# Start of the kernel: spreading the input RMS-norm gain over partitions with TensorE, and the PSUM layout and engine order of the token-transpose prologue

A Trainium2 kernel in raw Bass, reviewed for correctness before it was run.

## The reference

~~~python
import jax, jax.numpy as jnp
from jax import lax
import numpy as np
D_MODEL = 1024
BATCH = 1
SEQ = 512
DEPTH = 1
N_META = 16
N_HEADS = 16
HEAD_DIM = 64
D_ATTN = N_HEADS * HEAD_DIM
D_CONV = D_MODEL
CONV_WIDTH = 31
D_FF = 4 * D_MODEL
Q_BLOCK = 128
RMS_EPS = 1e-6
LN_EPS = 1e-5
PART_SIZES = [D_ATTN, D_ATTN, D_ATTN, N_HEADS, 2 * D_CONV, D_MODEL, D_MODEL]
PART_OFFSETS = [int(o) for o in np.cumsum([0] + PART_SIZES)]
N_IN = PART_OFFSETS[-1]
kernel_name = "fox_conformer_parallel_gated_hybrid"
def rms_norm(x, g):
    xf = x.astype(jnp.float32)
    y = xf * lax.rsqrt(jnp.mean(xf * xf, axis=-1, keepdims=True) + RMS_EPS)
    return (y * g.astype(jnp.float32)).astype(x.dtype)
def layer_norm(x, g, b):
    xf = x.astype(jnp.float32)
    mu = jnp.mean(xf, axis=-1, keepdims=True)
    xc = xf - mu
    var = jnp.mean(xc * xc, axis=-1, keepdims=True)
    y = xc * lax.rsqrt(var + LN_EPS) * g.astype(jnp.float32) + b.astype(jnp.float32)
    return y.astype(x.dtype)
def forgetting_attention(q, k, v, fg_logit):
    T = q.shape[1]
    scale = HEAD_DIM ** -0.5
    log_f = jax.nn.log_sigmoid(fg_logit.astype(jnp.float32))
    cum = jnp.transpose(jnp.cumsum(log_f, axis=1), (0, 2, 1))
    starts = [0] + list(range(N_META, T, Q_BLOCK))
    ends = starts[1:] + [T]
    outs = []
    for q0, q1 in zip(starts, ends):
        s = jnp.einsum('bqhd,bkhd->bhqk', q[:, q0:q1], k[:, :q1]).astype(jnp.float32) * scale
        s = s + cum[:, :, q0:q1, None] - cum[:, :, None, :q1]
        causal = jnp.arange(q0, q1)[:, None] >= jnp.arange(q1)[None, :]
        s = jnp.where(causal, s, -jnp.inf)
        p = jax.nn.softmax(s, axis=-1).astype(v.dtype)
        outs.append(jnp.einsum('bhqk,bkhd->bqhd', p, v[:, :q1]))
    return jnp.concatenate(outs, axis=1)
def causal_depthwise_conv(u, w, b):
    C = u.shape[-1]
    y = lax.conv_general_dilated(
        u, w[:, None, :].astype(u.dtype), window_strides=(1,),
        padding=((CONV_WIDTH - 1, 0),), dimension_numbers=('NWC', 'WIO', 'NWC'),
        feature_group_count=C)
    return y + b.astype(u.dtype)
def setup_inputs(seed: int = 0) -> dict:
    key = jax.random.key(seed)
    ks = jax.random.split(key, 20)
    nrm = lambda k, shape, fan_in: jax.random.normal(k, shape, jnp.float32) * (fan_in ** -0.5)
    gain = lambda k, shape: 1.0 + 0.02 * jax.random.normal(k, shape, jnp.float32)
    small = lambda k, shape: 0.02 * jax.random.normal(k, shape, jnp.float32)
    return {
        "x": jax.random.normal(ks[0], (BATCH, SEQ, D_MODEL), jnp.float32),
        "meta_tokens": jax.random.normal(ks[1], (N_META, D_MODEL), jnp.float32),
        "norm_mix_gain": gain(ks[2], (DEPTH, D_MODEL)),
        "w_in": nrm(ks[3], (DEPTH, D_MODEL, N_IN), D_MODEL),
        "b_forget": jax.random.uniform(ks[4], (DEPTH, N_HEADS), jnp.float32, 1.0, 6.0),
        "w_attn_out": nrm(ks[5], (DEPTH, D_ATTN, D_MODEL), D_ATTN),
        "b_glu": small(ks[6], (DEPTH, 2 * D_CONV)),
        "conv_dw_w": nrm(ks[7], (DEPTH, CONV_WIDTH, D_CONV), CONV_WIDTH),
        "conv_dw_b": small(ks[8], (DEPTH, D_CONV)),
        "conv_ln_gain": gain(ks[9], (DEPTH, D_CONV)),
        "conv_ln_bias": small(ks[10], (DEPTH, D_CONV)),
        "w_conv_out": nrm(ks[11], (DEPTH, D_CONV, D_MODEL), D_CONV),
        "b_conv_out": small(ks[12], (DEPTH, D_MODEL)),
        "w_out": nrm(ks[13], (DEPTH, D_MODEL, D_MODEL), D_MODEL),
        "norm_mlp_gain": gain(ks[14], (DEPTH, D_MODEL)),
        "w_mlp_up": nrm(ks[15], (DEPTH, D_MODEL, D_FF), D_MODEL),
        "w_mlp_down": nrm(ks[16], (DEPTH, D_FF, D_MODEL), D_FF),
        "final_norm_gain": gain(ks[17], (D_MODEL,)),
    }
def reference(x, meta_tokens, norm_mix_gain, w_in, b_forget, w_attn_out, b_glu,
              conv_dw_w, conv_dw_b, conv_ln_gain, conv_ln_bias, w_conv_out, b_conv_out,
              w_out, norm_mlp_gain, w_mlp_up, w_mlp_down, final_norm_gain):
    B = x.shape[0]
    meta = jnp.broadcast_to(meta_tokens[None].astype(x.dtype), (B, N_META, D_MODEL))
    h_res = jnp.concatenate([meta, x], axis=1)
    T = h_res.shape[1]
    o = PART_OFFSETS
    for l in range(DEPTH):
        hn = rms_norm(h_res, norm_mix_gain[l])
        w_l = w_in[l]
        part = lambda i: hn @ w_l[:, o[i]:o[i + 1]]
        q = part(0).reshape(B, T, N_HEADS, HEAD_DIM)
        k = part(1).reshape(B, T, N_HEADS, HEAD_DIM)
        v = part(2).reshape(B, T, N_HEADS, HEAD_DIM)
        fg = part(3) + b_forget[l]
        glu_in = part(4) + b_glu[l]
        gate_attn = jax.nn.sigmoid(part(5))
        gate_conv = jax.nn.sigmoid(part(6))
        a = forgetting_attention(q, k, v, fg).reshape(B, T, D_ATTN) @ w_attn_out[l]
        u = glu_in[..., :D_CONV] * jax.nn.sigmoid(glu_in[..., D_CONV:])
        c = causal_depthwise_conv(u, conv_dw_w[l], conv_dw_b[l])
        c = jax.nn.silu(layer_norm(c, conv_ln_gain[l], conv_ln_bias[l]))
        c = c @ w_conv_out[l] + b_conv_out[l]
        h_res = h_res + (gate_attn * a + gate_conv * c) @ w_out[l]
        hn = rms_norm(h_res, norm_mlp_gain[l])
        h_res = h_res + jnp.square(jax.nn.relu(hn @ w_mlp_up[l])) @ w_mlp_down[l]
    y = rms_norm(h_res, final_norm_gain)
    return y[:, N_META:]
_drawn_inputs = setup_inputs
def setup_inputs(seed=0):
    import zlib
    import numpy as np
    out = dict(_drawn_inputs(seed))
    spreads = {}
    factors = {'norm_mix_gain': 5.721,
     'b_glu': 7.921,
     'conv_dw_b': 14.712,
     'conv_ln_gain': 27.247,
     'conv_ln_bias': 27.649,
     'b_conv_out': 19.56,
     'norm_mlp_gain': 8.851,
     'final_norm_gain': 8.203}
    for name, (base, spread) in spreads.items():
        noise = np.random.default_rng([zlib.crc32(name.encode()), seed]).standard_normal(out[name].shape)
        drawn = base * np.exp(spread * noise) if base else spread * noise
        out[name] = __import__('jax').numpy.asarray(drawn.astype(out[name].dtype))
    for name, factor in factors.items():
        out[name] = (out[name] * factor).astype(out[name].dtype)
    return out
~~~

## The kernel before

This version passed the check below.

Parts that the change does not touch are left out, as marked.

~~~python
from contextlib import ExitStack
import concourse.bass as bass
from concourse import mybir
F32 = mybir.dt.float32
F32R = mybir.dt.float32r
ALU = mybir.AluOpType
ACT = mybir.ActivationFunctionType
AX_X = mybir.AxisListType.X
P = 128
D = 1024
KT = D // P
NT = 512
META = 16
T = NT + META
H = 16
HD = 64
PAIRS = H // 2
QT = NT // P
TAPS = 31
HALF = T // 2
FF = 4 * D
BLOCKS = FF // D
RMS_EPS = 1e-6
LN_EPS = 1e-5
MASKED = 1.0e30
O_Q, O_K, O_V, O_F = 0, D, 2 * D, 3 * D
O_GLU = O_F + H
O_GA = O_GLU + 2 * D
O_GC = O_GA + D
PAD = TAPS - 1 - META
UW = PAD + T
TAPS_FIRST = (10,) + (6,) * (KT - 1)
TAPS_EARLY = 12
TAPS_DONE = (13,) * (KT // 2) + (12,) * (KT // 2)
TAPS_FIRST_PAIR = (2, 3, 2, 2, 2, 2, 3, 2)
TAPS_STEP = {18: (3, 4, 1, 2, 1, 2, 3, 2), 19: (3, 4, 1, 2, 2, 2, 3, 2)}
# ... lines 37 to 43 left out
GLU_TAPS = [weave(second_taps(m - 1) if m else [], [(m, j) for j in range(TAPS_FIRST[m])]) for m in range(KT)]
MID_TAPS = weave(second_taps(KT - 1), [(m, TAPS_EARLY) for m in range(KT) if TAPS_DONE[m] > TAPS_EARLY])
LATE_TAPS = [weave(*([(m, j) for j in range(TAPS_DONE[m], TAPS)] for m in (m0, m0 + 1)))
             for m0 in range(0, KT, 2)]
CONV_AT = {mj: i + 1 for i, mj in enumerate([mj for part in (*GLU_TAPS, MID_TAPS, *LATE_TAPS) for mj in part])}
assert len(CONV_AT) == KT * TAPS
CENTRED_AT = {1: range(5), 2: (5, 6), 3: (7,)}
SQUARED_AT = {1: (0, 1, 2), 2: (3, 4), 3: (5, 6), 4: (7,)}
SUMMED_AFTER = {2: 0, 3: 1, 4: 2, 5: 3, 6: 4, 7: 5}
RAW = 4
SPLIT = 2
KT5 = QT + 1
VT = KT5 * P
SHORT_AT, LONG_AT = 0, 4 * P
FIRST_CELL = (0, 2, 0, 4)
CELLS = 9
N_F = 2
N_GLU = 1
N_PAIR = N_GLU + 2 * KT
N_GC = N_PAIR + 4 * PAIRS
N_AO = N_GC + KT
N_CO = N_AO + KT
N_WO = N_CO + KT
N_MLP = N_WO + KT
N_LAST = N_MLP + 2 * KT * (BLOCKS - 1)
N_ALL = N_MLP + 2 * KT * BLOCKS
DOWN_FROM = 3
LAST = [x for j in range(KT) for x in ([("up", j)] + ([("down", j - DOWN_FROM)] if DOWN_FROM <= j < KT - 1 else []))]
LAST += [("down", q) for q in range(KT - 1 - DOWN_FROM, KT)]
LAST_AT = {what: N_LAST + i for i, what in enumerate(LAST)}
assert len(LAST_AT) == 2 * KT
R_BGV = TAPS
R_BGS = TAPS + 1
R_CB = TAPS + 2
R_LG = TAPS + 3
R_LB = TAPS + 4
R_CO = TAPS + 5
R_G2 = TAPS + 6
NR = TAPS + 7
def build(nc, x, meta_tokens, norm_mix_gain, w_in, b_forget, w_attn_out, b_glu, conv_dw_w, conv_dw_b,
# ... lines 84 to 86 left out
    with ExitStack() as ctx:
        def sb(name, shape, dt=F32):
            return ctx.enter_context(nc.sbuf_tensor(name, shape, dt))
        def sem(name):
            return ctx.enter_context(nc.semaphore(name))
# ... lines 92 to 96 left out
        with ExitStack() as last_block:
            d_hi = last_block.enter_context(nc.sbuf_tensor("d_hi", [P, KT * NT], F32R))
# ... lines 99 to 102 left out
        with ExitStack() as pairs_only:
            k_a, k_b, q_a, q_b = (pairs_only.enter_context(nc.sbuf_tensor(name, [P, 2, 2, width], F32R))
                                  for name, width in (("k_a", T), ("k_b", T), ("q_a", NT), ("q_b", NT)))
            pt_hi, pt_lo = (pairs_only.enter_context(nc.sbuf_tensor(name, [P, CELLS * P], F32R))
                            for name in ("pt_hi", "pt_lo"))
            v_hl = pairs_only.enter_context(nc.sbuf_tensor("v_hl", [P, KT5, 2, P], F32R))
# ... lines 109 to 121 left out
        vT = sb("vT", [P, VT])
        ident = sb("ident", [P, P])
        with ExitStack() as last_block:
            d_lo = last_block.enter_context(nc.sbuf_tensor("d_lo", [P, KT * NT], F32R))
        u = sb("u", [P, KT * UW])
        mask = sb("mask", [P, T])
        prm = sb("prm", [P, KT * NR])
        ones = sb("ones", [P, 1])
        nmax = sb("nmax", [P, 8])
# ... lines 131 to 138 left out
        decay_dram = nc.dram_tensor("decay_dram", (2, H * T), F32R, kind="Internal").ap()
        pj = ctx.enter_context(nc.psum_tensor("pj", [P, 2, 1024], F32))
        pQ = ctx.enter_context(nc.psum_tensor("pQ", [P, 2048], F32))
        pS = pQ[:, 0:1024]
        pT6 = pQ[:, 1024:1536]
        pO7 = pQ[:, 1536:2048]
        pV = pj[:, :, :].rearrange("p a b -> p (a b)")[:, 512:512 + VT]
        x_tok = ga[:, :].rearrange("p (t d) -> p t d", d=D)
        xs_tok = cv[:, :].rearrange("p (t d) -> p t d", d=D)
        y_tok = x_tok
        x_again = xs_tok
        y_gain = xs_tok
        sq_sum = res[:, 0:NT]
        x_meta = pT[0:META, :, :].rearrange("p a b -> p (a b)")
        xs_meta = xs_meta_t[0:META, :]
        prow = u[0:NR, 0:D]
        gain_in = u[:, D:2 * D]
        gain_meta = u[0:META, 2 * D:3 * D]
        gain_bc = forget[:, :, :].rearrange("p a b -> p (a b)")[:, 0:D]
        f_e = forget[0:H, 0, 0:T]
        f_m = forget[0:H, 1, 0:T]
        f_l = forget[0:H, 2, 0:T]
        f_one = bc[0:H, :, :].rearrange("p a b -> p (a b)")[:, 0:T]
        dec_rows = tuple(part[0:H, 0:T] for part in (pt_hi, pt_lo))
        pads = prob[:, :].rearrange("p (a b) -> p a b", b=P)
        def scratch(i):
            return prob[:, i % 2 * NT:(i % 2 + 1) * NT]
        def probs(q, first=0, last=None):
            end = LONG_AT if q % 2 == 0 else LONG_AT + VT
            at = end - (q + 2) * P
            return prob[:, at + first:end if last is None else at + last]
        def turned(q):
            at = 1024 - (P if q == QT - 1 else 0)
            return pQ[:, at:at + (q + 2) * P]
        def cells(buf, q):
            return buf[:, FIRST_CELL[q] * P:(FIRST_CELL[q] + q + 2) * P]
        def count(k, it=None, per=0):
            return k if it is None else it * per + k
        def wait(eng, signal, k, it=None, per=0):
            if it is None and k <= 0:
                return
            assert k > 0
            eng.wait_ge(signal, count(k, it, per))
        def par(row, m):
            return prm[:, ds(m * NR + row, 1)]
        def feat(buf, m):
            return buf[:, ds(m * NT, NT)]
        def feat_in(buf, m):
            return buf[:, ds(m * NT, NT)]
        def conv_gate(m):
            return u[:, ds(m * UW, NT)]
        AT = 512 - HALF
        def prod(c, width=NT):
            if width == T:
                return pj[:, c % 2, AT:AT + T]
            return pj[:, 0, 0:NT] if c % 2 == 0 else pj[:, 1, 512:512 + NT]
        HW = D // 2
        down_hi = (d_hi[:, :], in_hi[:, 0:KT * HW])
        down_lo = (d_lo[:, :], in_lo[:, 0:KT * HW])
        def down_chunk(buf, q):
            at = q % (KT // 2) * P
            return buf[q // (KT // 2)].rearrange("p (k n) -> p k n", n=HW)[:, :, at:at + P]
        def raw_chunk(c):
            return raw[:, c % RAW, :].rearrange("p (k n) -> p k n", n=P)
        def y_psum(t, f):
            return (pQ if f == 0 else pj[:, :, :].rearrange("p a b -> p (a b)"))[:, t * HW:(t + 1) * HW]
        def y_half(buf, t, f):
            return buf[:, t, f * HW:(f + 1) * HW]
        def res_psum(t):
            return pQ[:, t % 2 * D:(t % 2 + 1) * D]
        def in_cols(buf, t):
            view = buf[:, :].rearrange("p (m t) -> p m t", t=T)
            return view[:, :, 0:META] if t == QT else view[:, :, META + t * P:META + (t + 1) * P]
        ORDER = (QT,) + tuple(range(QT))
        def in_psum(t):
            if t == QT:
                return pj[:, 1, 0:KT * META].rearrange("p (m t) -> p m t", t=META)
            return (pQ[:, 0:1024], pQ[:, 1024:2048])[t % 2].rearrange("p (m t) -> p m t", t=P)
        pPrm = pj[:, 1, 512:512 + KT * NR]
        w_f = w_hi[:, N_F % SPLIT, :].rearrange("p (k n) -> p k n", n=P)
        raw_f = raw[:, N_F % RAW, :].rearrange("p (k n) -> p k n", n=P)[:, :, 0:H]
        F_LO = 32
        def scores(q):
            nk = META + P * (q + 1)
            at = (512, 0, 512, AT)[q]
            return pS[:, at:at + nk]
        s_raw = [sem(f"s_raw{i}") for i in range(RAW)]
        s_hi = sem("s_hi")
        s_lo = sem("s_lo")
        s_mm = sem("s_mm")
        s_ev = sem("s_ev")
        s_vev = sem("s_vev")
        s_gev = sem("s_gev")
        s_qh = sem("s_qh")
        s_kh = sem("s_kh")
        s_dup = sem("s_dup")
        s_ql = sem("s_ql")
        s_kl = sem("s_kl")
        s_one2 = sem("s_one2")
        s_g1 = sem("s_g1")
        s_gm = sem("s_gm")
        s_again = sem("s_again")
        s_x = [sem(f"s_x{t}") for t in range(QT + 1)]
        s_par = sem("s_par")
        s_bf = sem("s_bf")
        s_const = sem("s_const")
        s_one = sem("s_one")
        s_pT = sem("s_pT")
        s_ss = sem("s_ss")
        s_sd = sem("s_sd")
        s_rstd = sem("s_rstd")
        s_xs = sem("s_xs")
        s_xT = sem("s_xT")
        s_inhi = sem("s_inhi")
# ... lines 253 to 259 left out
        s_pad = sem("s_pad")
        s_sig = sem("s_sig")
        s_u = sem("s_u")
        s_conv = sem("s_conv")
# ... lines 264 to 328 left out
        @block.sync
        def _(sp):
            def load(src, c, it=None, per=4):
                if it is not None or c >= RAW:
                    wait(sp, s_hi, c - RAW + 1, it, per)
                    wait(sp, s_lo, c - RAW + 1, it, per)
                sp.dma_start(raw[:, c % RAW, :].rearrange("p (k n) -> p k n", n=P), src).then_inc(s_raw[c % RAW], 16)
            def columns(w, col, rows=None):
                src = w[0][:, ds(col, P)] if rows is None else w[0][rows, ds(col, P)]
                return src.rearrange("(k p) n -> p k n", p=P)
            for t in range(QT):
                sp.dma_start(x_tok[:, t, :], x[0, t * P:(t + 1) * P, :]).then_inc(s_x[t], 16)
                if t == 0:
                    sp.dma_start(gain_in, norm_mix_gain[0].partition_broadcast(P)).then_inc(s_g1, 16)
                if t in (1, 3):
                    load(columns(w_in, O_GLU + (3 - t) // 2 * D), t // 2)
            load(columns(w_in, O_F), N_F)
            for c in range(2):
                load(columns(w_in, O_GLU + (1 - c) * D + P), N_GLU + 2 + c)
            with sp.Fori(0, KT // 2 - 1) as it:
                for c in range(4):
                    load(columns(w_in, it * (2 * P) + (O_GLU + (1 - c % 2) * D + (c // 2 + 2) * P)),
                         N_GLU + 4 + c, it)
            with sp.Fori(1, PAIRS + 1) as i:
                for c, o in enumerate((O_V, O_Q, O_K, O_GA)):
                    load(columns(w_in, i * P + (o - P)), N_PAIR - 4 + c, i)
            with sp.Fori(0, KT // 4) as it:
                for j in range(4):
                    load(columns(w_in, it * (4 * P) + (O_GC + j * P)), N_GC + j, it)
            for first, w in ((N_AO, w_attn_out), (N_CO, w_conv_out), (N_WO, w_out)):
                if w is w_out:
                    sp.wait_ge(s_clo, KT)
                    sp.dma_start(x_again, x[0].rearrange("(t p) d -> p t d", p=P)).then_inc(s_again, 16)
                with sp.Fori(0, KT // 4) as it:
                    for j in range(4):
                        load(columns(w, it * (4 * P) + j * P), first + j, it)
            with sp.Fori(0, BLOCKS - 1) as b:
                for j in range(KT):
                    load(columns(w_mlp_up, b * D + j * P), N_MLP + j, b, 2 * KT)
# ... lines 368 to 370 left out
            for (what, j), c in LAST_AT.items():
                load(columns(w_mlp_up, last + j * P) if what == "up" else
                     columns(w_mlp_down, j * P, ds(last, D)), c)
            sp.wait_ge(s_mix, KT)
            sp.dma_start(gain_bc, final_norm_gain.partition_broadcast(P)).then_inc(s_gain, 16)
            for t in range(QT):
                sp.wait_ge(s_y0, t + 1)
                sp.dma_start(out[0, t * P:(t + 1) * P, 0:HW], y_half(y_tok, t, 0)).then_inc(s_out, 16)
            sp.wait_ge(s_out, 2 * 16 * QT)
        @block.gpsimd
        def _(pool):
            nc.gpsimd.memset(eps_rms[:, :], RMS_EPS).then_inc(s_const, 1)
            nc.gpsimd.memset(ident[:, :], 0.0).then_inc(s_const, 1)
            nc.gpsimd.memset(mask[:, :], 0.0).then_inc(s_const, 1)
            nc.gpsimd.memset(ones[:, :], 1.0).then_inc(s_const, 1)
# ... lines 386 to 425 left out
        def _(act):
            A = nc.scalar.activation
            def high(c, it=None, per=4):
                wait(act, s_raw[c % RAW], 16 * (c // RAW + 1), it, 16 * per // RAW)
                wait(act, s_mm, c - SPLIT + 1, it, per)
                A(w_hi[:, c % SPLIT, :], raw[:, c % RAW, :], ACT.Copy).then_inc(s_hi, 1)
            def up_high(j):
                c = LAST_AT["up", j]
                act.wait_ge(s_raw[c % RAW], 16 * (c // RAW + 1))
                act.wait_ge(s_mm, N_LAST + j - SPLIT + 1)
                A(w_hi[:, (N_LAST + j) % SPLIT, :], raw[:, c % RAW, :], ACT.Copy).then_inc(s_hi, 1)
            def down_high(q):
                c = LAST_AT["down", q]
                act.wait_ge(s_raw[c % RAW], 16 * (c // RAW + 1))
                A(down_chunk(down_hi, q), raw_chunk(c), ACT.Copy).then_inc(s_hi, 1)
            act.dma_start(x_meta, meta_tokens[:, :]).then_inc(s_x[QT], 16)
            act.dma_start(gain_meta, norm_mix_gain[0].partition_broadcast(META)).then_inc(s_gm, 16)
            act.wait_ge(s_const, 1)
            A(sd[:, 0:1], eps_rms[:, :], ACT.Sqrt).then_inc(s_sd, 1)
            act.wait_ge(s_sd, 1)
            def token_root(i, t):
                n = P if t < QT else META
                src = x_tok[:, t, :] if t < QT else x_meta
                act.wait_ge(s_x[t], 16)
                wait(act, s_ss, i)
                A(junk[0:n, 0:D], src, ACT.Square, accum_out=ss[0:n, t:t + 1]).then_inc(s_ss, 1)
                act.wait_ge(s_ss, i + 1)
                A(sd[0:n, t:t + 1], ss[0:n, t:t + 1], ACT.Sqrt, bias=eps_rms[0:n, :], scale=1.0 / D).then_inc(s_sd, 1)
            def in_high(i, t):
                act.wait_ge(s_xT, i + 1)
                A(in_cols(in_hi, t), in_psum(t), ACT.Copy).then_inc(s_inhi, 1)
            token_root(0, ORDER[0])
            token_root(1, ORDER[1])
            token_root(2, ORDER[2])
            in_high(0, ORDER[0])
            in_high(1, ORDER[1])
            high(0)
            in_high(2, ORDER[2])
            token_root(3, ORDER[3])
            token_root(4, ORDER[4])
            high(1)
            in_high(3, ORDER[3])
            in_high(4, ORDER[4])
            act.wait_ge(s_pT, 1)
            A(prm[:, :], pPrm, ACT.Copy).then_inc(s_sig, 1)
            act.wait_ge(s_sig, 1)
            def gate_sigmoid(m, g, it=None):
                act.wait_ge(s_mm, count(g + 1, it, 4))
                act.wait_ge(s_u, count(m + 1, it, 2))
                A(vT[:, 0:T], prod(g, T), ACT.Sigmoid, bias=par(R_BGS, count(m, it, 2))).then_inc(s_sig, 1)
            gate_sigmoid(0, 0)
            act.wait_ge(s_raw[N_F % RAW], 16)
            A(w_f[:, :, 0:H], raw_f, ACT.Copy).then_inc(s_hi, 1)
            high(N_GLU + 2)
            high(N_GLU + 3)
            gate_sigmoid(1, N_GLU + 2)
            high(N_GLU + 4)
            act.wait_ge(s_f, 2)
            A(f_e, f_e, ACT.Abs).then_inc(s_f, 1)
# ... lines 485 to 487 left out
            A(f_e, f_e, ACT.Ln, bias=ones[0:H, 0:1]).then_inc(s_f, 1)
            high(N_GLU + 5)
            act.wait_ge(s_f, 7)
            A(dec_rows[0], f_m, ACT.Copy).then_inc(s_f, 1)
            with act.Fori(0, KT // 2 - 1) as it:
                for j in range(2):
                    g = N_GLU + 2 * j + 4
                    gate_sigmoid(j + 2, g, it)
                    high(g + 2, it)
                    high(g + 3, it)
            def exponential(s, k, it=None):
                U = 8 * k + s
                wait(act, s_max, U + 1, it, 16)
                nk = META + P * (s % QT + 1)
                A(probs(s % QT, 0, nk), probs(s % QT, 0, nk), ACT.Exp, bias=nmax[:, s:s + 1], scale=-1.0,
                  accum_out=rsum[:, s:s + 1]).then_inc(s_exp, 1)
            def normalise(s, k, it=None):
                U = 8 * k + s
                wait(act, s_rinv, U + 1, it, 16)
                nk = META + P * (s % QT + 1)
                A(probs(s % QT, 0, nk), probs(s % QT, 0, nk), ACT.Copy, scale=rinv[:, s:s + 1]).then_inc(s_pn, 1)
            def probs_high(s, k, it=None):
                U = 8 * k + s
# ... lines 511 to 727 left out
        def _(dve):
            V = nc.vector
            def low(c, it=None, per=4):
                wait(dve, s_hi, c + 1, it, per)
                V.tensor_tensor(w_lo[:, c % SPLIT, :], raw[:, c % RAW, :], w_hi[:, c % SPLIT, :].bitcast(F32),
# ... lines 733 to 738 left out
            def down_low(q):
                c = LAST_AT["down", q]
                dve.wait_ge(s_hi, c + 1)
                V.tensor_tensor(down_chunk(down_lo, q), raw_chunk(c), down_chunk(down_hi, q).bitcast(F32),
                                ALU.subtract).then_inc(s_lo, 1)
            V.memset(f_one, 1.0).then_inc(s_one, 1)
            V.memset(vT[:, T:VT], 0.0).then_inc(s_one, 1)
            for cell in (3, 8):
                V.memset(pads[:, cell, META:P], 0.0).then_inc(s_pads, 1)
            V.memset(q_b[HD:HD + 2, :, :, :].bitcast(F32), -1.0).then_inc(s_one2, 1)
            def scale_tokens(i, t):
                n = P if t < QT else META
                dve.wait_ge(s_sd, i + 2)
                V.reciprocal(rstd[0:n, t:t + 1], sd[0:n, t:t + 1]).then_inc(s_rstd, 1)
                dve.wait_ge(s_rstd, i + 1)
                dve.wait_ge(s_g1 if t < QT else s_gm, 16)
                V.scalar_tensor_tensor(out=xs_tok[:, t, :] if t < QT else xs_meta,
                                       in0=x_tok[:, t, :] if t < QT else x_meta, scalar=rstd[0:n, t:t + 1],
                                       in1=gain_in if t < QT else gain_meta, op0=ALU.mult, op1=ALU.mult).then_inc(s_xs, 1)
            def in_low(i, t):
                dve.wait_ge(s_inhi, i + 1)
                V.tensor_tensor(in_cols(in_lo, t), in_psum(t), in_cols(in_hi, t).bitcast(F32),
                                ALU.subtract).then_inc(s_inlo, 1)
            scale_tokens(0, ORDER[0])
            scale_tokens(1, ORDER[1])
            scale_tokens(2, ORDER[2])
            in_low(0, ORDER[0])
            in_low(1, ORDER[1])
            low(0)
            in_low(2, ORDER[2])
            scale_tokens(3, ORDER[3])
            scale_tokens(4, ORDER[4])
            low(1)
            in_low(3, ORDER[3])
            in_low(4, ORDER[4])
            dve.wait_ge(s_sig, 1)
            dve.wait_ge(s_xs, QT + 1)
            V.memset(u[:, :].rearrange("p (m t) -> p m t", t=UW)[:, :, 0:PAD], 0.0).then_inc(s_u, 1)
            def forget_low():
                dve.wait_ge(s_hi, N_F + 1)
                V.tensor_tensor(w_f[:, :, F_LO:F_LO + H], raw_f, w_f[:, :, 0:H].bitcast(F32),
# ... lines 780 to 788 left out
            def forget_scan():
                dve.wait_ge(s_f, 5)
                V.tensor_tensor(f_l, f_e, f_m, ALU.subtract).then_inc(s_f, 1)
                dve.wait_ge(s_f, 6)
                dve.wait_ge(s_one, 1)
                V.tensor_tensor_scan(f_m, f_one, f_l, 0.0, ALU.mult, ALU.add).then_inc(s_f, 1)
            def forget_split():
                dve.wait_ge(s_f, 8)
                V.tensor_tensor(dec_rows[1], f_m, dec_rows[0].bitcast(F32), ALU.subtract).then_inc(s_f, 1)
            def tap(m, j):
                dst = feat(cv, m)
                src = u[:, ds(m * UW + j, NT)]
                if j == 0:
                    dve.wait_ge(s_u, m + 2)
                    V.tensor_scalar(dst, src, par(0, m), par(R_CB, m), ALU.mult, ALU.add).then_inc(s_conv, 1)
                else:
                    dve.wait_ge(s_conv, CONV_AT[m, j - 1])
                    V.scalar_tensor_tensor(out=dst, in0=src, scalar=par(j, m), in1=dst, op0=ALU.mult,
                                           op1=ALU.add).then_inc(s_conv, 1)
            forget_low()
            for m in range(KT):
                g = glu_gate(m)
                dve.wait_ge(s_mm, g + 2)
                dve.wait_ge(s_sig, m + 2)
                V.scalar_tensor_tensor(out=u[:, ds(m * UW + PAD, T)], in0=prod(g + 1, T), scalar=par(R_BGV, m),
                                       in1=vT[:, 0:T], op0=ALU.add, op1=ALU.mult).then_inc(s_u, 1)
                if m == 0:
                    low(N_GLU + 2)
# ... lines 817 to 835 left out
            def row_least(s, k):
                U = 8 * k + s
# ... lines 838 to 842 left out
            def sum_reciprocal(s, k):
                U = 8 * k + s
# ... lines 845 to 991 left out
            def silu(m):
                dve.wait_ge(s_y, 2 * m + 2)
                V.tensor_tensor(feat(cv, m), pT[:, m % 2, :], scratch(m), ALU.mult).then_inc(s_s, 1)
                dve.wait_ge(s_chi, m + 1)
                V.tensor_tensor(feat_in(in_lo, m), feat(cv, m), feat_in(in_hi, m).bitcast(F32),
                                ALU.subtract).then_inc(s_clo, 1)
            for m in range(KT):
                c = N_AO + m
                V.tensor_tensor(feat(cv, m), feat(cv, m), bc[:, 1, :], ALU.mult).then_inc(s_t, 1)
                if m:
                    low(c + 1)
# ... lines 1003 to 1005 left out
                dve.wait_ge(s_gas, m + 1)
                V.tensor_tensor(feat(ga, m), prod(c), feat(ga, m), ALU.mult).then_inc(s_ev, 1)
            silu(KT - 1)
            with dve.Fori(0, KT // 4) as it:
                for j in range(4):
# ... lines 1011 to 1015 left out
                    V.scalar_tensor_tensor(out=pT[:, j % 2, :], in0=prod(c), scalar=par(R_CO, m), in1=conv_gate(m),
                                           op0=ALU.add, op1=ALU.mult).then_inc(s_ev, 1)
                    dve.wait_ge(s_ev, it * 4 + (c - N_AO + 3))
                    V.tensor_tensor(feat(ga, m), pT[:, j % 2, :], feat(ga, m), ALU.add).then_inc(s_mix, 1)
# ... lines 1020 to 1036 left out
            def mlp(k, it=None):
                for j in range(KT):
# ... lines 1039 to 1047 left out
                    V.scalar_tensor_tensor(out=pT[:, j % 2, :], in0=prod(c), scalar=0.0, in1=bc[:, 0, :],
                                           op0=ALU.max, op1=ALU.mult).then_inc(s_relu, 1)
                    wait(dve, s_fhi, KT * k + j + 1, it, KT)
                    V.tensor_tensor(feat(mid_lo, j), scratch(j), feat(mid_hi, j).bitcast(F32),
# ... lines 1052 to 1062 left out
            for j in range(KT):
# ... lines 1064 to 1070 left out
                V.scalar_tensor_tensor(out=pT[:, j % 2, :], in0=prod(N_LAST + j), scalar=0.0, in1=bc[:, 0, :],
                                       op0=ALU.max, op1=ALU.mult).then_inc(s_relu, 1)
                dve.wait_ge(s_fhi, KT * k + j + 1)
                V.tensor_tensor(feat(mid_lo, j), scratch(j), feat(mid_hi, j).bitcast(F32),
# ... lines 1075 to 1081 left out
            def times_gain(t, f):
                dve.wait_ge(s_h, f * QT + t + 1)
                V.tensor_tensor(y_half(y_gain, t, f), y_half(y_tok, t, f), gain_bc[:, f * HW:(f + 1) * HW],
                                ALU.mult).then_inc(s_hg, 1)
            dve.wait_ge(s_gain, 16)
            for t in range(QT):
# ... lines 1088 to 1094 left out
            for t in range(QT):
# ... lines 1096 to 1100 left out
                V.tensor_scalar(y_half(y_tok, t, 0), y_half(y_gain, t, 0), rstd[:, t:t + 1], None,
                                ALU.mult).then_inc(s_y0, 1)
        @block.tensor
        def _(pe):
            mm = nc.tensor.matmul
            total = 3 * KT
            def chunk(c, i0, i1, rhs_hi, rhs_lo, width=NT, first=None):
                stride = T if c < N_AO else NT
                full = width == T
                base = META if c < N_AO and not full else 0
                for i in range(i0, i1):
                    kt, what = divmod(i, 3)
# ... lines 1113 to 1117 left out
                    if full:
                        for h in range(2):
                            last = mm(prod(c, T)[:, h * HALF:(h + 1) * HALF], wt,
                                      src[:, kt * T + h * HALF:kt * T + (h + 1) * HALF], **flags)
                    else:
                        at = kt * stride + base
                        last = mm(prod(c), wt, src[:, at:at + NT], **flags)
                if i1 == total:
                    last.then_inc(s_mm, 1)
            def begin(c, it=None, per=4):
                wait(pe, s_lo, c + 1, it, per)
                wait(pe, s_ev, c - N_AO + 1, it, per)
            def tokens_transpose(i, t):
                pe.wait_ge(s_xs, i + 1)
                if i >= 3:
                    pe.wait_ge(s_inlo, i - 1)
                for m in range(KT):
                    src = xs_tok[:, t, m * P:(m + 1) * P] if t < QT else xs_meta[:, m * P:(m + 1) * P]
                    n = P if t < QT else META
                    last = nc.tensor.transpose(in_psum(t)[:, m, :], src, ident[0:n, 0:n])
                last.then_inc(s_xT, 1)
            def keep_busy(n):
                for _ in range(n):
                    nc.tensor.transpose(pj[:, 0, 0:P], ident[:, :], ident[:, :])
            def half_tile(c, h, order=(0, 1, 2), between=None):
                for n, what in enumerate(order):
                    if n == 1 and between is not None:
                        between()
                    if what == 0:
                        pe.wait_ge(s_hi, c + 1)
                        pe.wait_ge(s_inhi, 3 + 2 * h)
                    elif what == 1:
                        pe.wait_ge(s_inlo, 3 + 2 * h)
                    else:
                        pe.wait_ge(s_lo, c + 1)
                    for kt in range(KT):
                        last = mm(prod(c, T)[:, h * HALF:(h + 1) * HALF],
                                  (w_hi, w_hi, w_lo)[what][:, c % SPLIT, kt * P:(kt + 1) * P],
                                  (in_hi, in_lo, in_hi)[what][:, kt * T + h * HALF:kt * T + (h + 1) * HALF],
                                  start=n == 0 and kt == 0, stop=n == 2 and kt == KT - 1)
                return last
            def forget_products():
                for n, src in enumerate((in_hi, in_lo)):
                    for kt in range(KT):
                        for h in range(2):
                            last = mm(prod(N_F, T)[0:F_LO + H, h * HALF:(h + 1) * HALF], w_f[:, kt, 0:F_LO + H],
                                      src[:, kt * T + h * HALF:kt * T + (h + 1) * HALF],
                                      start=n == 0 and kt == 0, stop=n == 1 and kt == KT - 1)
                last.then_inc(s_mm, 1)
            def glu_chunks(m, g, it=None):
                pe.wait_ge(s_lo, count(g + 1, it, 4))
                pe.wait_ge(s_sig, count(m + 1, it, 2))
                chunk(g, 0, total, in_hi, in_lo, T)
                pe.wait_ge(s_lo, count(g + 2, it, 4))
                pe.wait_ge(s_u, count(m + 1, it, 2))
                if m == 1:
                    pe.wait_ge(s_f, 1)
                chunk(g + 1, 0, total, in_hi, in_lo, T)
            pe.wait_ge(s_const, 7)
            keep_busy(30)
            tokens_transpose(0, ORDER[0])
            keep_busy(4)
            tokens_transpose(1, ORDER[1])
            keep_busy(8)
            tokens_transpose(2, ORDER[2])
            pe.wait_ge(s_par, 16 * 7)
            for m in range(KT):
                last = nc.tensor.transpose(pPrm[:, m * NR:(m + 1) * NR], prow[:, m * P:(m + 1) * P],
                                           ident[0:NR, 0:NR])
            last.then_inc(s_pT, 1)
            half_tile(0, 0, (0, 2, 1))
            tokens_transpose(3, ORDER[3])
            half_tile(1, 0, (0, 2, 1), lambda: tokens_transpose(4, ORDER[4]))
            half_tile(0, 1).then_inc(s_mm, 1)
            pe.wait_ge(s_sig, 1)
            half_tile(1, 1).then_inc(s_mm, 1)
            pe.wait_ge(s_lo, N_F + 1)
            pe.wait_ge(s_sig, 2)
            forget_products()
            glu_chunks(1, N_GLU + 2)
            with pe.Fori(0, KT // 2 - 1) as it:
                for j in range(2):
                    glu_chunks(j + 2, N_GLU + 2 * j + 4, it)
            def unit_scores(s, k, it=None):
                U = 8 * k + s
                h, q = divmod(s, QT)
                if s == 0:
# ... lines 1205 to 1211 left out
                dst = scores(q)
                nk = META + P * (q + 1)
                rows = HD + 2
                for a, b in (((0, nk),) if q < 3 else ((0, HALF), (HALF, nk))):
                    mm(dst[:, a:b], q_a[:, k % 2, h, q * P:(q + 1) * P], k_a[:, k % 2, h, a:b], start=True, stop=False)
                    last = mm(dst[:, a:b], q_b[0:rows, k % 2, h, q * P:(q + 1) * P], k_b[0:rows, k % 2, h, a:b],
                              start=False, stop=True)
                last.then_inc(s_S, 1)
            def unit_transpose(s, k, it=None):
                U = 8 * k + s
# ... lines 1222 to 1226 left out
                for t in range(q + 2):
                    last = nc.tensor.transpose(turned(q)[:, t * P:(t + 1) * P], probs(q, t * P, (t + 1) * P), ident[:, :])
                last.then_inc(s_T, 1)
            def half_out(h, half, k, it=None):
                q0 = 2 * half
                wait(pe, s_ptl, 8 * k + 4 * h + q0 + 2, it, 16)
# ... lines 1233 to 1253 left out
            CUTS = (0, 4, 7, 11, total // 2)
            def pair_step(s, k, it=None):
# ... lines 1256 to 1284 left out
                chunk(c, at[3], at[4], in_hi, in_lo, width)
            pe.wait_ge(s_sig, KT + 1)
            pe.wait_ge(s_one2, 1)
            pe.wait_ge(s_one, 2)
            pe.wait_ge(s_pads, 2)
            for k in range(2):
# ... lines 1291 to 1298 left out
            for s in range(8):
                pair_step(s, PAIRS + 1)
                if s == 0:
                    pe.wait_ge(s_csum, KT + 1)
                    pe.wait_ge(s_mean, 1)
                    pe.wait_ge(s_max, 8 * PAIRS)
                    mm(pS[:, 0:NT], mean_w[:, :], conv_sum[:, :], start=True, stop=True).then_inc(s_mu, 1)
                if s == 7:
                    pe.wait_ge(s_sqsum, KT + 1)
                    mm(pS[:, NT:2 * NT], mean_w[:, :], sq_sum, start=True, stop=True).then_inc(s_var, 1)
            for n0, hi, lo, ready in ((N_AO, mid_hi, mid_lo, s_olo), (N_CO, in_hi, in_lo, s_clo)):
                with pe.Fori(0, KT // 4) as it:
                    for j in range(4):
                        begin(n0 + j, it)
                        chunk(n0 + j, 0, total, hi, lo,
                              first=(lambda kt: pe.wait_ge(ready, kt + 1)) if j == 0 else None)
            for m in range(KT):
                c = N_WO + m
# ... lines 1317 to 1321 left out
                last.then_inc(s_rT, 1)
                chunk(c, 0, total, mid_hi, mid_lo, first=(lambda kt: pe.wait_ge(s_mlo, kt + 1)) if m == 0 else None)
            def mlp_begin(c, k, j, it, up):
                wait(pe, s_lo, c + 1, it, 2 * KT)
# ... lines 1326 to 1335 left out
            def mlp(k, it=None):
                for j in range(KT):
                    c = N_MLP + 2 * KT * k + j
                    mlp_begin(c, k, j, it, True)
                    first = (lambda kt: pe.wait_ge(s_glo, kt + 1)) if k == 0 and j == 0 else None
                    chunk(c, 0, total // 2, in_hi, in_lo, first=first)
                    if k == 0 and j == 0:
                        pe.wait_ge(s_hacc, KT + 1)
                        mm(pS[:, 0:NT], mean_w[:, :], bc[:, 1, :], start=True, stop=True).then_inc(s_hsum, 1)
                    chunk(c, total // 2, total, in_hi, in_lo, first=first)
                for j in range(KT):
                    c = N_MLP + 2 * KT * k + KT + j
                    mlp_begin(c, k, j, it, False)
                    chunk(c, 0, total, mid_hi, mid_lo,
                          first=(lambda kt: wait(pe, s_flo, KT * k + kt + 1, it, KT)) if j == 0 else None)
            mlp(0)
            with pe.Fori(0, BLOCKS - 2) as it:
# ... lines 1353 to 1387 left out
_INS = ["x", "meta_tokens", "norm_mix_gain", "w_in", "b_forget", "w_attn_out", "b_glu", "conv_dw_w", "conv_dw_b",
        "conv_ln_gain", "conv_ln_bias", "w_conv_out", "b_conv_out", "w_out", "norm_mlp_gain", "w_mlp_up",
        "w_mlp_down", "final_norm_gain"]
_OUTS = [((1, NT, D), "float32")]
def kernel(**inputs):
# ... lines 1393 to 1398 left out
    for name in _INS:
        a = _np.ascontiguousarray(inputs[name])
        arrays[f"in_{name}_dram"] = a
        args.append(nc.dram_tensor(f"in_{name}_dram", a.shape, _mybir.dt.from_np(a.dtype), kind="ExternalInput").ap())
    for i, (shape, dtype) in enumerate(_OUTS):
        dt = _mybir.dt.from_np(_np.dtype(dtype))
        args.append(nc.dram_tensor(f"out_{i}_dram", shape, dt, kind="ExternalOutput").ap())
# ... lines 1406 to 1410 left out
~~~

## The change

The input gain used to reach all 128 partitions through broadcast DMAs, one for the token tiles and one for the meta tokens. This version loads a single 4 KiB row. It multiplies that row by a row of ones on TensorE, and VectorE reads the spread gain straight from PSUM in `scale_tokens`. The meta-token transpose and the parameter transpose move to the other half of `pj` to make room. A few prologue steps on ScalarE, VectorE and TensorE are reordered so that the first GLU products start earlier.

~~~diff
--- before.py
+++ after.py
@@ -151,10 +151,10 @@
         sq_sum = res[:, 0:NT]
         x_meta = pT[0:META, :, :].rearrange("p a b -> p (a b)")
         xs_meta = xs_meta_t[0:META, :]
         prow = u[0:NR, 0:D]
-        gain_in = u[:, D:2 * D]
-        gain_meta = u[0:META, 2 * D:3 * D]
+        gain_row = u[0:1, D:2 * D]
+        gain_all = pj[:, 1, :]
         gain_bc = forget[:, :, :].rearrange("p a b -> p (a b)")[:, 0:D]
         f_e = forget[0:H, 0, 0:T]
         f_m = forget[0:H, 1, 0:T]
         f_l = forget[0:H, 2, 0:T]
@@ -211,11 +211,11 @@
             return view[:, :, 0:META] if t == QT else view[:, :, META + t * P:META + (t + 1) * P]
         ORDER = (QT,) + tuple(range(QT))
         def in_psum(t):
             if t == QT:
-                return pj[:, 1, 0:KT * META].rearrange("p (m t) -> p m t", t=META)
+                return pj[:, 0, 0:KT * META].rearrange("p (m t) -> p m t", t=META)
             return (pQ[:, 0:1024], pQ[:, 1024:2048])[t % 2].rearrange("p (m t) -> p m t", t=P)
-        pPrm = pj[:, 1, 512:512 + KT * NR]
+        pPrm = pj[:, 0, 512:512 + KT * NR]
         w_f = w_hi[:, N_F % SPLIT, :].rearrange("p (k n) -> p k n", n=P)
         raw_f = raw[:, N_F % RAW, :].rearrange("p (k n) -> p k n", n=P)[:, :, 0:H]
         F_LO = 32
         def scores(q):
@@ -235,9 +235,9 @@
         s_ql = sem("s_ql")
         s_kl = sem("s_kl")
         s_one2 = sem("s_one2")
         s_g1 = sem("s_g1")
-        s_gm = sem("s_gm")
+        s_gp = sem("s_gp")
         s_again = sem("s_again")
         s_x = [sem(f"s_x{t}") for t in range(QT + 1)]
         s_par = sem("s_par")
         s_bf = sem("s_bf")
@@ -337,10 +337,8 @@
                 src = w[0][:, ds(col, P)] if rows is None else w[0][rows, ds(col, P)]
                 return src.rearrange("(k p) n -> p k n", p=P)
             for t in range(QT):
                 sp.dma_start(x_tok[:, t, :], x[0, t * P:(t + 1) * P, :]).then_inc(s_x[t], 16)
-                if t == 0:
-                    sp.dma_start(gain_in, norm_mix_gain[0].partition_broadcast(P)).then_inc(s_g1, 16)
                 if t in (1, 3):
                     load(columns(w_in, O_GLU + (3 - t) // 2 * D), t // 2)
             load(columns(w_in, O_F), N_F)
             for c in range(2):
@@ -437,10 +435,10 @@
             def down_high(q):
                 c = LAST_AT["down", q]
                 act.wait_ge(s_raw[c % RAW], 16 * (c // RAW + 1))
                 A(down_chunk(down_hi, q), raw_chunk(c), ACT.Copy).then_inc(s_hi, 1)
+            act.dma_start(gain_row, norm_mix_gain).then_inc(s_g1, 16)
             act.dma_start(x_meta, meta_tokens[:, :]).then_inc(s_x[QT], 16)
-            act.dma_start(gain_meta, norm_mix_gain[0].partition_broadcast(META)).then_inc(s_gm, 16)
             act.wait_ge(s_const, 1)
             A(sd[:, 0:1], eps_rms[:, :], ACT.Sqrt).then_inc(s_sd, 1)
             act.wait_ge(s_sd, 1)
             def token_root(i, t):
@@ -456,19 +454,19 @@
                 A(in_cols(in_hi, t), in_psum(t), ACT.Copy).then_inc(s_inhi, 1)
             token_root(0, ORDER[0])
             token_root(1, ORDER[1])
             token_root(2, ORDER[2])
+            high(0)
             in_high(0, ORDER[0])
             in_high(1, ORDER[1])
-            high(0)
             in_high(2, ORDER[2])
             token_root(3, ORDER[3])
             token_root(4, ORDER[4])
             high(1)
             in_high(3, ORDER[3])
-            in_high(4, ORDER[4])
             act.wait_ge(s_pT, 1)
             A(prm[:, :], pPrm, ACT.Copy).then_inc(s_sig, 1)
+            in_high(4, ORDER[4])
             act.wait_ge(s_sig, 1)
             def gate_sigmoid(m, g, it=None):
                 act.wait_ge(s_mm, count(g + 1, it, 4))
                 act.wait_ge(s_u, count(m + 1, it, 2))
@@ -750,22 +748,22 @@
                 n = P if t < QT else META
                 dve.wait_ge(s_sd, i + 2)
                 V.reciprocal(rstd[0:n, t:t + 1], sd[0:n, t:t + 1]).then_inc(s_rstd, 1)
                 dve.wait_ge(s_rstd, i + 1)
-                dve.wait_ge(s_g1 if t < QT else s_gm, 16)
+                dve.wait_ge(s_gp, 1)
                 V.scalar_tensor_tensor(out=xs_tok[:, t, :] if t < QT else xs_meta,
                                        in0=x_tok[:, t, :] if t < QT else x_meta, scalar=rstd[0:n, t:t + 1],
-                                       in1=gain_in if t < QT else gain_meta, op0=ALU.mult, op1=ALU.mult).then_inc(s_xs, 1)
+                                       in1=gain_all[0:n, :], op0=ALU.mult, op1=ALU.mult).then_inc(s_xs, 1)
             def in_low(i, t):
                 dve.wait_ge(s_inhi, i + 1)
                 V.tensor_tensor(in_cols(in_lo, t), in_psum(t), in_cols(in_hi, t).bitcast(F32),
                                 ALU.subtract).then_inc(s_inlo, 1)
             scale_tokens(0, ORDER[0])
             scale_tokens(1, ORDER[1])
             scale_tokens(2, ORDER[2])
             in_low(0, ORDER[0])
+            low(0)
             in_low(1, ORDER[1])
-            low(0)
             in_low(2, ORDER[2])
             scale_tokens(3, ORDER[3])
             scale_tokens(4, ORDER[4])
             low(1)
@@ -1137,9 +1135,9 @@
                     last = nc.tensor.transpose(in_psum(t)[:, m, :], src, ident[0:n, 0:n])
                 last.then_inc(s_xT, 1)
             def keep_busy(n):
                 for _ in range(n):
-                    nc.tensor.transpose(pj[:, 0, 0:P], ident[:, :], ident[:, :])
+                    nc.tensor.transpose(pj[:, 0, D - P:D], ident[:, :], ident[:, :])
             def half_tile(c, h, order=(0, 1, 2), between=None):
                 for n, what in enumerate(order):
                     if n == 1 and between is not None:
                         between()
@@ -1173,24 +1171,32 @@
                 if m == 1:
                     pe.wait_ge(s_f, 1)
                 chunk(g + 1, 0, total, in_hi, in_lo, T)
             pe.wait_ge(s_const, 7)
-            keep_busy(30)
+            keep_busy(4)
+            pe.wait_ge(s_one, 1)
+            pe.wait_ge(s_g1, 16)
+            for half in range(2):
+                last = mm(gain_all[:, half * NT:(half + 1) * NT], f_one[0:1, 0:P],
+                          gain_row[:, half * NT:(half + 1) * NT], start=True, stop=True)
+            last.then_inc(s_gp, 1)
+            keep_busy(8)
             tokens_transpose(0, ORDER[0])
             keep_busy(4)
             tokens_transpose(1, ORDER[1])
-            keep_busy(8)
+            keep_busy(6)
             tokens_transpose(2, ORDER[2])
             pe.wait_ge(s_par, 16 * 7)
             for m in range(KT):
                 last = nc.tensor.transpose(pPrm[:, m * NR:(m + 1) * NR], prow[:, m * P:(m + 1) * P],
                                            ident[0:NR, 0:NR])
             last.then_inc(s_pT, 1)
             half_tile(0, 0, (0, 2, 1))
             tokens_transpose(3, ORDER[3])
-            half_tile(1, 0, (0, 2, 1), lambda: tokens_transpose(4, ORDER[4]))
+            tokens_transpose(4, ORDER[4])
+            half_tile(1, 0, (0, 2, 1))
+            pe.wait_ge(s_sig, 1)
             half_tile(0, 1).then_inc(s_mm, 1)
-            pe.wait_ge(s_sig, 1)
             half_tile(1, 1).then_inc(s_mm, 1)
             pe.wait_ge(s_lo, N_F + 1)
             pe.wait_ge(s_sig, 2)
             forget_products()
~~~

## The check

The check is the build for the chip, then a run in the instruction-level simulator with its race detector on. The run must end, and the outputs must be finite and agree with the reference within bounds. The ways it can end:

A. it passes
B. a data race: two accesses to the same memory (SBUF, PSUM or DRAM) that nothing orders, a PSUM bank conflict among them
C. a semaphore race: a wait that different increments can meet, or an increment or clear that is not ordered with a wait and can change what the wait sees
D. deadlock or hang: instructions wait on each other for ever, whether the build finds the cycle, the simulator stops, or the run times out
E. NaN or inf turns up in an output or on the way
F. wrong values: finite, but they differ from the reference by more than the check allows
G. a read of memory that was never written or still holds another tile's data, or an access out of bounds
H. the build refuses the kernel: no space, an operand or instruction that the hardware rules do not allow, or a check of the builder such as low-precision accumulation
I. the chip stops the program with an error

## The review, before the run

**Bank map.** `pj` is [P, 2, 1024] fp32, so it holds four 512-column banks.
- Bank 0 is `pj[:,0,0:512]`, and bank 1 is `pj[:,0,512:1024]`.
- Banks 2 and 3 are the two halves of `pj[:,1,:]`. `pQ` holds the other four banks.
- `gain_all` takes banks 2 and 3.
- `in_psum(QT)` is now bank 0, columns 0:128.
- `pPrm` is bank 1, columns 512:816. `keep_busy` writes bank 1, columns 896:1024.
- `prod(c, T)` starts at AT = 248. Half 0 of chunk 0 is therefore bank 0, columns 248:512, and half 1 is bank 1, columns 512:776. Chunk 1 uses banks 2 and 3.

**Least trusted: bank 0.** VectorE reads it in `in_low(0, QT)`. TensorE writes it in `half_tile(0, 0, (0, 2, 1))`.
- Before the first matmul of that half tile, TensorE has waited on `s_const`, `s_one`, `s_g1`, `s_xs` up to 3, `s_par`, `s_hi` 1 and `s_inhi` 3.
- `s_xs` 3 proves VectorE only through `scale_tokens(2)`, which precedes `in_low(0)`.
- `s_inhi` 3 and `s_hi` 1 come from ScalarE. Its waits up to there are `s_const`, `s_sd`, `s_x`, `s_ss`, `s_raw` and `s_xT`, and none carries VectorE's `in_low`.
- The first waits that would cover it come too late. `s_lo` 1 follows `in_low(0)` on VectorE, but it is waited on only after eight matmuls. `s_inlo` 3 comes after sixteen.
- The columns differ (0:128 against 248:512), but the bank and partitions are the same. The Trainium skill's PSUM page says a TensorE write and a VectorE read of one bank and quadrant collide even at disjoint columns, so the guard must be by bank.
- In the old layout the meta transpose sat in bank 2. The first TensorE write there was `half_tile(1, 0)`, after `tokens_transpose(3)` had waited for `s_inlo` 2. The move loses that protection.
- In likely timing `in_low(0)` is short, and two 1024-element ScalarE copies follow `in_high(0)`. An actual overlap is therefore unlikely. Only a check by ordering and by bank would report it.

**`gain_all`, banks 2 and 3.** `s_gp` orders the matmuls before all five VectorE reads. TensorE next writes bank 2 in `half_tile(1, 0)`, now after `tokens_transpose(4)` and its `s_xs` 5 wait. All gain reads are finished by then. Safe.

**`pPrm`, bank 1.** The `pe.wait_ge(s_sig, 1)` now stands before `half_tile(0, 1)`. The ScalarE copy is done before the overwrite. The `keep_busy` writes in this bank are TensorE's own earlier work, before the `pPrm` transposes, and ScalarE's wait for `s_pT` covers them. Safe.

**`gain_row` in `u`.** It is disjoint from `prow` (columns 0:1024). The pad memset on VectorE overlaps it, for instance at column 1084. VectorE has already waited for `s_gp`, which follows the reading matmuls. Safe.

**`f_one`.** The memset is the first VectorE increment of `s_one`, so TensorE's wait for 1 matches it. VectorE needs nothing from TensorE before that memset. Safe.

**Deadlock.**
- `high(0)` needs only its load.
- `tokens_transpose(4)` needs `s_xs` 5 and `s_inlo` 3. Neither depends on `half_tile(1, 0)`.
- The `prm` copy needs `s_pT` and follows `in_high(3)`, which needs `s_xT` 4. TensorE issues both before it waits for `s_sig` 1.
- `in_high(4)` and `in_low(4)` then release the second halves. No cycle.

**Counts.** `s_g1` gets 16 from one DMA and `s_gp` gets 1. `s_xs`, `s_inhi`, `s_inlo` and `s_mm` keep their totals.

**Shapes and legality.**
- The matmul has K = 1, M = 128 and N = 512 per bank, fp32 on both sides.
- `scalar_tensor_tensor` takes one PSUM tensor, `gain_all[0:n, :]`, and its other tensor comes from SBUF.
- The DMA is [1, 1024] to [1, 1024].

**Numerics.** The product is 1.0 times the gain with one term, so fp32 keeps it. The transposed meta values are in columns the half tile never writes, so values should stay right even with the bank conflict.

Chances: A 0.36, B 0.56, C 0.01, D 0.02, E 0.01, F 0.01, G 0.01, H 0.02, I 0.00.

Forecast: B.

## The result

The version failed with a data race.

~~~text
PsumBankConflict: PSUM bank conflict (core 0): PE WRITE(pj) and the earlier DVE READ(pj) both use PSUM bank 0, partitions 0-31, and nothing orders them: the earlier instruction is DVE instruction #12 and engine PE is only synchronized with DVE instructions through #11. Two engines may not access one 2048-byte PSUM bank within the same 32-partition quadrant at the same time, reads included and whether or not their bytes overlap (here partitions 0-127 on DVE and 0-127 on PE): the bank is one single-ported RAM per partition and the hardware does not arbitrate. On trn2 the NEFF runs to completion and NRT reports TRAINIUM_NC_ERROR_TYPE_PSUM_COLLISION (NRT_EXEC_COMPLETED_WITH_ERR, code 1004), a colliding read can return corrupted data and a colliding Activation or DVE write is mostly dropped; measured for every pairing of a PE write, an Activation read or write and a DVE read or write in one block, clean across quadrants and across banks. Order the two with a semaphore wait, or put them on different banks. (neuron-cc's scheduler fences such pairs, in a pass concourse does not run; Tile serializes the accesses to each PSUM bank.)
Prior Instruction I-1953 : DVE TensorTensor wait:S[s_inhi]>=1 out=[dt.float32r@in_lo_set:[[4224, 128], [528, 8], [1, 16]]] in=[dt.float32@pj_set:[[2048, 128], [1, 128]], dt.float32@in_hi_set:[[4224, 128], [528, 8], [1, 16]]] op=AluOpType.subtract  update:S[s_inlo]++1
Current Instruction I-3981 :  PE Matmult wait:S[s_inhi]>=3 out=[dt.float32@pj_set+248:[[2048, 128], [1, 264]]] in=[dt.float32r@in_hi_set:[[4224, 128], [1, 264]], dt.float32r@w_hi_set:[[2048, 128], [1, 128]]] start_tensor_calc=True stop_tensor_calc=False tile_size=(128, 128) tile_position=(0, 0) 
~~~

## The repair

A later version passed the same check. Against the failing version:

~~~diff
--- before.py
+++ after.py
@@ -1184,18 +1184,19 @@
             keep_busy(4)
             tokens_transpose(1, ORDER[1])
             keep_busy(6)
             tokens_transpose(2, ORDER[2])
             pe.wait_ge(s_par, 16 * 7)
             for m in range(KT):
                 last = nc.tensor.transpose(pPrm[:, m * NR:(m + 1) * NR], prow[:, m * P:(m + 1) * P],
                                            ident[0:NR, 0:NR])
             last.then_inc(s_pT, 1)
+            pe.wait_ge(s_inlo, 1)
             half_tile(0, 0, (0, 2, 1))
             tokens_transpose(3, ORDER[3])
             tokens_transpose(4, ORDER[4])
             half_tile(1, 0, (0, 2, 1))
             pe.wait_ge(s_sig, 1)
             half_tile(0, 1).then_inc(s_mm, 1)
             half_tile(1, 1).then_inc(s_mm, 1)
             pe.wait_ge(s_lo, N_F + 1)
             pe.wait_ge(s_sig, 2)
~~~

## Why

**What the change moved.** The failing version gives banks 2 and 3 of `pj` to `gain_all`. The meta-token transpose therefore moves to bank 0: `return pj[:, 0, 0:KT * META].rearrange("p (m t) -> p m t", t=META)`, columns 0:128. Bank 0 is also where the first GLU half tile goes. `prod(0, T)` is `pj[:, c % 2, AT:AT + T]` with AT = 512 − 264 = 248. Half 0 is thus columns 248:512, the `pj_set+248` and 264 columns of the message.

**The two accesses.** The read is `in_low(0, ORDER[0])`, where `ORDER[0]` is QT. It subtracts `in_hi` from `in_psum(QT)` on VectorE. The write is the first matmul of `half_tile(0, 0, (0, 2, 1))`, with `w_hi` and `in_hi` as operands.

**Why nothing orders them.** Counting VectorE from the top of its block gives:
- five memsets, #1 to #5: `f_one`, `vT`, two `pads` cells, `q_b`;
- three `scale_tokens` calls of two instructions each, #6 to #11;
- `in_low(0)`, #12.

TensorE's strongest tie to VectorE at that point is `pe.wait_ge(s_xs, i + 1)` in `tokens_transpose(2, ...)`, that is `s_xs` ≥ 3, which is #11. This matches "only synchronized with DVE instructions through #11".

The two waits before the first matmul, `pe.wait_ge(s_hi, c + 1)` and `pe.wait_ge(s_inhi, 3 + 2 * h)`, are met by ScalarE. ScalarE's earlier waits do not include `in_low`. `s_lo` ≥ 1 would cover #12, because `low(0)` follows `in_low(0)`, but with order (0, 2, 1) it is waited on after eight matmuls. `pe.wait_ge(s_inlo, 3 + 2 * h)` comes after sixteen.

**Why the old version passed.** The meta transpose was then in bank 2. The first later TensorE write there was `half_tile(1, 0, ...)`. It came after the whole of `half_tile(0, 0, (0, 2, 1))`, which waits for `s_lo` 1 and `s_inlo` 3 on its way, and after `tokens_transpose(3, ...)`, whose `pe.wait_ge(s_inlo, i - 1)` asks for 2. Those existing waits protected the read, and moving the buffer to bank 0 put a writer ahead of all of them.

**The repair.** It is one line, `pe.wait_ge(s_inlo, 1)`, before `half_tile(0, 0, (0, 2, 1))`. In the shown code the first increment of `s_inlo` is the completion of `in_low(0)`, so TensorE cannot write bank 0 again, after the meta transpose itself, until that read is done. This cures the conflict: it adds the missing order and does not hide the accesses. It closes no cycle, since `in_low(0)` needs only `s_inhi` 1, and the VectorE work before it needs nothing from the half tile. ScalarE's read in `in_high(0, ...)` was already covered by `s_inhi` 3.

The rest of the change stands unaltered in the passing version: the gain matmuls, `s_gp`, the bank 1 place of `pPrm`, the moved `keep_busy` target, and the reordering. None of it needed repair.

**What is not settled.** No run shows whether the two accesses overlap in time on hardware, or whether the simulated values were right in the failing version.

## On a chip

If the read and the matmul overlap in time, yes: the Trainium skill's page on PSUM says a TensorE write against a VectorE read of one bank and quadrant raises `PSUM_COLLISION`, disjoint columns included, and that the colliding read mostly gets wrong data, which here would be the low part of the meta tokens in `in_lo`. The code makes overlap look unlikely, because the matmul also waits for two later ScalarE copies after `in_high(0)`, but nothing guarantees it; no chip run is shown.

## The review in hindsight

The review was right, and the step that decided it was comparing the strongest VectorE count known to TensorE with the place of the read: "`s_xs` 3 proves VectorE only through `scale_tokens(2)`, which precedes `in_low(0)`". It then showed that `s_lo` 1 and `s_inlo` 3 come eight and sixteen matmuls too late, and that the old bank had been covered by the `s_inlo` 2 wait. The tool names the same pair and the same limit.

One real flaw stands under Numerics: "values should stay right even with the bank conflict". That rests on disjoint columns. The PSUM page the review itself leans on says colliding reads return wrong data at disjoint columns too, so on a chip the claim can be relied on only if the accesses do not overlap. The 0.36 left for a pass also looks generous, since the check runs a race detector that works by ordering, and the missing order had been fully worked out.

## What to carry to other kernels

When a PSUM buffer moves to another bank, list every access to it and the accesses by other engines to the whole new bank before and after, on any columns and reads included, and find the wait that orders each pair. A wait that protected the old bank may come after the first writer of the new one. A semaphore from one reading engine (here `s_inhi` from ScalarE) does not by itself cover a second engine's read of the same buffer: of the second engine's work it covers only what the first engine's own waits had covered. Count the second engine's own increments up to the read.
